# A change to a kernel

A Trainium2 kernel in raw Bass. Each change is traced through the code before it is run; then its result is given, and at the end why.

## The inputs

From the reference program:

~~~python
D_MODEL = 1024
BATCH = 1
SEQ = 1024
DEPTH = 1
GLA_HEADS = 4
GLA_DK = 64
GLA_DV = 128
GLA_KEY_W = GLA_HEADS * GLA_DK
GLA_VAL_W = GLA_HEADS * GLA_DV
GLA_GATE_RANK = 16
GLA_GATE_NORMALIZER = 16.0
GLA_CHUNK = 64
POOL_GROUPS = 4
POOL_WINDOWS = (2, 4, 8, 16)
POOL_W = D_MODEL // 2
POOL_GW = POOL_W // POOL_GROUPS
IN_WIDTHS = (GLA_KEY_W, GLA_KEY_W, GLA_VAL_W, GLA_VAL_W, GLA_GATE_RANK, POOL_W, D_MODEL, D_MODEL)
D_IN = sum(IN_WIDTHS)
N_GROUPS = 4
EXPERTS_PER_GROUP = 8
N_EXPERTS = N_GROUPS * EXPERTS_PER_GROUP
TOP_K_IN_GROUP = 2
D_EXPERT = 256
MOE_BLOCK = 128
NORM_EPS = 1e-6
MIX_WIDTH = D_MODEL
CONV_WIDTH = MIX_WIDTH // 2
ATTN_HEADS = 8
HEAD_DIM = (MIX_WIDTH - CONV_WIDTH) // ATTN_HEADS
ATTN_WIDTH = ATTN_HEADS * HEAD_DIM
CONV_K = 3
DILATED_CONFIGS = ((128, 1), (512, 4), (2048, 16))
Q_BLOCK = 128
NUM_BUCKETS = 32
MAX_DISTANCE = 1024
EPS = 1e-6
NEG = -1e30
_drawn_inputs = setup_inputs
def setup_inputs(seed=0):
    out = dict(first_inputs(seed))
    for name, value in second_inputs(seed + 1).items():
        if name != "x":
            out[name + "_2"] = value
    return out
def setup_inputs(seed=0):
    import zlib
    import numpy as np
    out = dict(_drawn_inputs(seed))
    spreads = {}
    factors = {'b_router_group': 7.763,
     'b_router_expert': 3.416,
     'conv_b_2': 8.0,
     'q_norm_w_2': 8.0,
     'k_norm_w_2': 8.0,
     'rel_bias_2': 3.091}
    for name, (base, spread) in spreads.items():
        noise = np.random.default_rng([zlib.crc32(name.encode()), seed]).standard_normal(out[name].shape)
        drawn = base * np.exp(spread * noise) if base else spread * noise
        out[name] = __import__('jax').numpy.asarray(drawn.astype(out[name].dtype))
    for name, factor in factors.items():
        out[name] = (out[name] * factor).astype(out[name].dtype)
    return out
~~~

## The kernel

This version passes the check below. Parts that the changes do not touch are left out, as marked.

~~~python
import numpy as np
import concourse.bass as bass
from concourse import mybir
F32 = mybir.dt.float32
F32R = mybir.dt.float32r
BF16 = mybir.dt.bfloat16
I32 = mybir.dt.int32
U32 = mybir.dt.uint32
ALU = mybir.AluOpType
ACTF = mybir.ActivationFunctionType
AX_X = mybir.AxisListType.X
P = 128
T = 1024
D = 1024
NT = T // P
KC = D // P
EPS = 1e-6
NEG = -1e30
NE = 32
NOV = 15
ROWS = (NE + NOV) * P
NGA = 384
NGB = 512
KB = 1024
def constants():
# ... lines 26 to 33 left out
    inv = np.zeros((4, 16), np.float32)
    for g in range(4):
        inv[g] = 1.0 / np.minimum(np.arange(16) + 1.0, float(2 << g))
    c["inv"] = np.broadcast_to(inv.reshape(1, 64), (P, 64))
    c["iota32"] = np.broadcast_to(np.arange(32, dtype=np.float32), (P, 32))
    c["base"] = np.broadcast_to(np.arange(32, dtype=np.float32) * 128.0, (P, 32))
    c["tok"] = (p[:, None] + 128.0 * np.arange(8)[None, :]).astype(np.float32)
    order = ["ident", "cumtri", "blk", "upper", "ones", "inv", "iota32", "base", "tok"]
    at, n = {}, 0
    for k in order:
        at[k] = (n, c[k].shape[1])
# ... lines 45 to 47 left out
    def bucket(rel):
        n = np.abs(rel)
        nf = np.maximum(n, 1).astype(np.float32)
        large = 8 + (np.log(nf / np.float32(8)) / np.float32(np.log(1024 / 8)) * np.float32(8)).astype(np.int32)
        return np.where(rel > 0, 16, 0) + np.where(n < 8, n, np.minimum(large, 15))
    da = np.arange(NGA) - 191
    m = np.arange(NGB) - 255
    mult = np.concatenate([(np.abs(da) <= 64).astype(int), (np.abs(m) <= 64).astype(int) + (m % 4 == 0)])
# ... lines 56 to 62 left out
class Sem:
    def __init__(self, nc, name):
        self.s = nc.alloc_semaphore(name)
        self.n = 0
class Build:
    def __init__(self, nc):
        self.nc = nc
        self.pe, self.act, self.dve, self.pool, self.sp = nc.tensor, nc.scalar, nc.vector, nc.gpsimd, nc.sync
        self.engines = [self.pe, self.act, self.dve, self.pool, self.sp]
        self.sem = {k: Sem(nc, "s_" + k) for k in ("pe", "act", "dve", "pool")}
        self.memo = {}
        self.dsem = {}
        self.base = (nc.sbuf_base + 31) // 32 * 32
        self.psum = nc.alloc_psum_tensor("ps", [P, 8, 512], F32)
        self.free = [[] for _ in range(8)]
        self.nbank = 0
        self.kept = set()
    def sb(self, name, shape, dt, off):
        return self.nc.alloc_sbuf_tensor_at(name, shape, dt, offset=self.base + off)
    def wait(self, eng, *toks):
        for t in toks:
            if t is None:
                continue
            if isinstance(t, list):
                self.wait(eng, *t)
                continue
            s, v = t
            key = (id(eng), id(s))
            if self.memo.get(key, 0) < v:
                eng.wait_ge(s.s, v)
                self.memo[key] = v
    def inc(self, ins, s, d=1):
        ins.then_inc(s.s, d)
        s.n += d
        return (s, s.n)
    def P(self, ins):
        return self.inc(ins, self.sem["pe"])
    def A(self, ins):
        return self.inc(ins, self.sem["act"])
    def V(self, ins):
        return self.inc(ins, self.sem["dve"])
    def G(self, ins):
        return self.inc(ins, self.sem["pool"])
    def dma(self, eng, slot, out, in_, **kw):
        if slot not in self.dsem:
            self.dsem[slot] = Sem(self.nc, "d_" + slot)
        return self.inc(eng.dma_start(out, in_, **kw), self.dsem[slot], 16)
    def banks(self, n):
        while self.nbank % 8 + n > 8 or any(self.nbank % 8 + j in self.kept for j in range(n)):
            self.nbank += 1
        b = self.nbank % 8
        self.nbank += n
        for j in range(b, b + n):
            self.wait(self.pe, self.free[j])
            self.free[j] = []
        return b
    def release(self, b, n, *toks):
        for j in range(b, b + n):
            self.free[j] = self.free[j] + list(toks)
    def barrier(self, engines=None):
        toks = [(s, s.n) for s in self.sem.values() if s.n]
        for e in engines or self.engines:
            self.wait(e, toks)
def fa(ap, dims):
    return bass.AP(ap.tensor, ap.offset, [list(ap.ap[0])] + [list(d) for d in dims])
class Stream:
    def __init__(self, b, name, tiles, raw, hi, lo, guard=()):
        self.b, self.tiles, self.name = b, tiles, name
        self.raw = [b.sb(f"{name}_raw{i}", [P, 8, 256], F32, o) for i, o in enumerate(raw)]
        self.hi = [b.sb(f"{name}_hi{i}", [P, 8, 256], F32R, o) for i, o in enumerate(hi)]
        self.lo = [b.sb(f"{name}_lo{i}", [P, 8, 256], F32R, o) for i, o in enumerate(lo)]
        self.guard = list(guard)
        self.loaded, self.split_tok, self.used = {}, {}, {}
        self.nl = self.ns = 0
    def load(self):
        i = self.nl
        if i >= len(self.tiles):
            return
        self.nl += 1
        b, n = self.b, len(self.raw)
        b.wait(b.sp, self.guard if i == 0 else None, self.split_tok.get(i - n))
        toks = []
        for j, (k0, k1, c0, c1, src) in enumerate(self.tiles[i]):
            toks.append(b.dma(b.sp, f"{self.name}{i % n}_{j}", self.raw[i % n][:, k0:k1, c0:c1], src))
        self.loaded[i] = toks
    def split(self):
        i = self.ns
        if i >= len(self.tiles):
            return
        self.ns += 1
        b, n, m = self.b, len(self.raw), len(self.hi)
        kk = max(t[1] for t in self.tiles[i])
        cc = max(t[3] for t in self.tiles[i])
        raw, hi, lo = self.raw[i % n][:, 0:kk, 0:cc], self.hi[i % m][:, 0:kk, 0:cc], self.lo[i % m][:, 0:kk, 0:cc]
        b.wait(b.act, self.loaded[i], self.used.get(i - m))
        ta = b.A(b.act.activation(hi, raw, ACTF.Copy))
        b.wait(b.dve, self.loaded[i], self.used.get(i - m), ta)
        tv = b.V(b.dve.tensor_tensor(lo, raw, hi, ALU.subtract))
        self.split_tok[i] = [ta, tv]
    def ahead(self, i):
        while self.ns < min(i + 2, len(self.tiles)):
            self.split()
            self.load()
    def parts(self, i):
        m = len(self.hi)
        return self.hi[i % m], self.lo[i % m]
def col_tile(w, c0, width=256):
    src = w[:, c0:c0 + width].rearrange("(k p) n -> p k n", p=P)
    return [(0, src.shape[1], 0, width, src)]
def build(nc, a, out, meta):
    at = meta
    b = Build(nc)
    pe, act, dve, pool, sp = b.pe, b.act, b.dve, b.pool, b.sp
    ps = b.psum
    wait = b.wait
    ncst = a["c_table"].shape[1]
    cst = b.sb("cst", [P, ncst], F32, 0)
# ... lines 180 to 182 left out
    upb = b.sb("upb", [P, P], BF16, o)
    o += 256
    oneb = b.sb("oneb", [P, P], BF16, o)
# ... lines 186 to 196 left out
    assert o <= 15 * KB
    def cs(name):
        n, w = at[name]
        return cst[:, n:n + w]
    ident = cs("ident")
    t_c = [b.dma(act, "cst", cst[:], a["c_table"]), b.dma(act, "cmask", cmask[:], a["c_mask"])]
# ... lines 203 to 216 left out
    def dram(name, shape, dt=F32):
        return nc.dram_tensor(name, shape, dt).ap()
    sgd = dram("sgd", [2 * D, T])
    h2d = dram("h2d", [T, D])
    tab = dram("tab", [ROWS, 1])
    yd = dram("yd", [ROWS, D])
    gad = dram("gad", [8, NGA + NGB])
    x3d = dram("x3d", [T, D])
# ... lines 225 to 227 left out
    def rstd_chain(ss, n, scale):
        wait(dve, (b.sem["act"], b.sem["act"].n), (b.sem["dve"], b.sem["dve"].n))
        t = b.V(dve.tensor_scalar(ss, ss, scale, EPS, ALU.mult, ALU.add))
        wait(dve, t)
        t = b.V(dve.reciprocal(ss, ss))
        wait(act, t)
        return b.A(act.activation(ss, ss, ACTF.Sqrt))
# ... lines 235 to 259 left out
    zt = b.sb("zt", [P, D], F32, 203 * KB + 512)
    t_z = b.G(pool.memset(zt[:], 0.0))
    wait(pool, t_z)
    t_tab0 = b.dma(pool, "tab0", tab.rearrange("(b p) n -> b (p n)", p=P), zt[0:NE + NOV, 0:P])
    for j in range(NOV):
        t_yz = b.dma(pool, "yz", yd[(NE + j) * P:(NE + j + 1) * P, :], zt[:])
    def split_evac(src, hi, lo, *toks):
        wait(act, *toks)
        ta = b.A(act.activation(hi, src, ACTF.Copy))
        wait(dve, *toks, ta)
        tv = b.V(dve.tensor_tensor(lo, src, hi, ALU.subtract))
        return ta, tv
    tsq = []
    for i in range(NT):
        wait(act, t_x[i], tsq[i - 2] if i >= 2 else None)
        s2 = xs[i % 2]
        tsq.append(b.A(act.activation(s2[:], xt[i][:], ACTF.Square, accum_out=stat[:, i:i + 1])))
# ... lines 277 to 280 left out
    t_up = []
    wait(dve, t_c)
    t_up.append(b.V(dve.tensor_copy(upb[:], cs("upper"))))
    t_up.append(b.V(dve.tensor_copy(oneb[:], cs("ones"))))
    wait(pe, t_c)
    tr_free = [None, None]
    for i in range(NT):
# ... lines 288 to 296 left out
        ta, tv = split_evac(src, hhi[:, :, i * P:(i + 1) * P], hlo[:, :, i * P:(i + 1) * P], t)
# ... lines 298 to 302 left out
    def mm3_channels(W, c0, H, kk, k0=0, koff=0):
        bk = b.banks(2)
        (whi, wlo), (xhi, xlo) = W, H
        for k in range(kk):
            for j, (w, x) in enumerate(((whi, xhi), (whi, xlo), (wlo, xhi))):
                for half in range(2):
                    last = pe.matmul(ps[:, bk + half, :], w[:, k0 + k, c0:c0 + P],
                                     x[:, koff + k, half * 512:(half + 1) * 512],
                                     start=(k == 0 and j == 0), stop=(k == kk - 1 and j == 2))
        return bk, b.P(last)
    def mm3_tokens(W, lhs):
        bk = b.banks(1)
        for k in range(KC):
            for j, (x, w) in enumerate(((0, 0), (0, 1), (1, 0))):
                last = pe.matmul(ps[:, bk, 0:256], lhs(x, k), W[w][:, k, :],
                                 start=(k == 0 and j == 0), stop=(k == KC - 1 and j == 2))
        return bk, b.P(last)
    H1 = (hhi, hlo)
    def wait_parts(i):
        wait(pe, st.split_tok[i])
    n = 0
    t_uT, t_q, t_k, t_v, t_rg = [], [], [], [], []
    for tt in range(2):
# ... lines 326 to 409 left out
        last = pe.matmul(ps[:, zb + i // 2, (i % 2) * 256:(i % 2) * 256 + 256], alow[0:17, i * P:(i + 1) * P], wa[0:17, :],
                         start=True, stop=True)
# ... lines 412 to 472 left out
        def inc_at(c, hp):
            col = ((c - 4 * c4) // 2) * 256 + hp * P
            return ib + c % 2, col
# ... lines 476 to 501 left out
    def scores(i):
# ... lines 503 to 507 left out
        t = b.P(last)
        wait(dve, t, t_stz, st_free[i % 2], t_c)
        m = fa(cmask[:], [(0, 2), (1, P)])
        for hl in range(2):
# ... lines 512 to 517 left out
        def o_(h, lo=0, hi=P):
            return ps[lo:hi, ob + h % 2, (h // 2) * P:(h // 2 + 1) * P]
# ... lines 520 to 543 left out
    def gla_turn(i, t):
        tb = b.banks(1)
        wait(pe, t)
        for h in range(4):
            last = pe.transpose(ps[:, tb, h * P:(h + 1) * P], osc[i % 2][:, h * P:(h + 1) * P], ident)
        t = b.P(last)
        os_free[i % 2] = t
        ta, tv = split_evac(ps[:, tb, :].rearrange("p (h t) -> p h t", h=4), ohi[:, :, i * P:(i + 1) * P],
                            olo[:, :, i * P:(i + 1) * P], t)
        b.release(tb, 1, ta, tv)
        t_oT.extend([ta, tv])
# ... lines 555 to 569 left out
    for w in (uT[0], uT[1], uT[2], uT[3], pbuf[0], pbuf[1]):
        t = b.V(dve.memset(w[:, 0:16], 0.0))
    wait(dve, t, t_uT, t_c, t_small)
    dfree = [None, None]
    t_mix = []
    for g in range(4):
        cur = uT[g]
# ... lines 577 to 599 left out
        ta = b.A(act.activation(mhi[:, g, :], src, ACTF.Copy, scale=vecs[:, g:g + 1]))
# ... lines 601 to 609 left out
    def sg_load(m):
        for s in range(2):
            wait(sp, sgfree.get(m - 2), t_sg[m + 8 * s])
            t_sgl[m, s] = b.dma(sp, f"sgl{s}{m % 2}", sg[s][m % 2][:], sgd[(m + 8 * s) * P:(m + 8 * s + 1) * P, :])
# ... lines 614 to 620 left out
    for tt in range(4):
# ... lines 622 to 649 left out
    t_P2 = t2
# ... lines 651 to 653 left out
    h2T = [b.sb(f"h2T{i}", [P, KC, P], F32, 87 * KB + i * 4 * KB) for i in range(2)]
    g2b = b.sb("g2b", [P, D], F32, 201 * KB)
    wr = b.sb("wr", [P, KC, 36], F32, 205 * KB)
    pers = 10 * KB
    dsti = b.sb("dsti", [P, NT, 2], I32, pers)
    wgt = b.sb("wgt", [P, NT, 2], F32, pers + 64)
    rowi = b.sb("rowi", [P, NE + NOV], I32, pers + 128)
    rowt = b.sb("rowt", [NE + NOV, P], F32, pers + 384)
    ovi = b.sb("ovi", [1, 32], I32, pers + 1024)
    brb = b.sb("brb", [P, 36], F32, pers + 1280)
    wait(sp, t_P2)
    t_xr = [b.dma(sp, f"xr{i}", x1[:, i, :], a["x"][i * P:(i + 1) * P, :]) for i in range(NT)]
    wo.split()
# ... lines 667 to 671 left out
    t_wr = [b.dma(sp, "wr", wr[:], a["w_router"].rearrange("(k p) n -> p k n", p=P)),
            b.dma(sp, "brb", brb[:], a["b_router"].partition_broadcast(P)),
            b.dma(sp, "g2b", g2b[:], a["norm2_g"].partition_broadcast(P))]
    t_wo = wo.split_tok[3]
    wait(pe, t_g)
    t_x1 = {}
    def out_proj(i, tt):
        wait(pe, wo.split_tok[tt])
        bk, t = mm3_tokens(wo.parts(tt), lambda x, k: (ghi, glo)[x][:, k, i * P:(i + 1) * P])
        wait(dve, t, t_xr[i])
        dst = x1[:, i, tt * 256:tt * 256 + 256]
        t_x1[i, tt] = b.V(dve.tensor_tensor(dst, dst, ps[:, bk, 0:256], ALU.add))
        b.release(bk, 1, t_x1[i, tt])
        return t
    lb = b.banks(1)
    b.kept = {lb}
    lg = ps[:, lb, :].rearrange("p (i n) -> p i n", i=NT)
    h2free, hTfree = [None, None], [None, None]
    t_h2d, t_h2 = [], {}
    def h2_norm(i):
        wait(act, [t_x1[i, tt] for tt in range(4)], t_wo, h2free[i % 2])
        b.A(act.activation(h2[i % 2][:], x1[:, i, :], ACTF.Square, accum_out=stat[:, 48 + i:49 + i]))
        t = rstd_chain(stat[:, 48 + i:49 + i], 1, 1.0 / D)
        wait(dve, t, t_wr)
        t_h2[i] = b.V(dve.scalar_tensor_tensor(h2[i % 2][:], x1[:, i, :], stat[:, 48 + i:49 + i], g2b[:], ALU.mult, ALU.mult))
        wait(pool, t_h2[i])
        t_h2d.append(b.dma(pool, f"h2d{i % 2}", h2d[i * P:(i + 1) * P, :], h2[i % 2][:]))
    def h2_turn(i):
        bk = b.banks(2)
        wait(pe, t_h2[i])
        for k in range(KC):
            last = pe.transpose(ps[:, bk + k // 4, (k % 4) * P:(k % 4 + 1) * P], h2[i % 2][:, k * P:(k + 1) * P], ident)
        t = b.P(last)
        h2free[i % 2] = [t, t_h2d[i]]
        wait(act, t, hTfree[i % 2])
        ta = b.A(act.activation(h2T[i % 2][:], ps[:, bk:bk + 2, :].rearrange("p b (k t) -> p (b k) t", t=P), ACTF.Copy))
        b.release(bk, 2, ta)
        return ta
    def h2_logits(i, ta):
        wait(pe, ta, t_wr)
        for k in range(KC):
            last = pe.matmul(lg[:, i, 0:36], h2T[i % 2][:, k, :], wr[:, k, :], start=(k == 0), stop=(k == KC - 1))
        hTfree[i % 2] = b.P(last)
    for i in range(NT):
        out_proj(i, 0)
    turned = {}
    for i in range(NT + 2):
        if 0 <= i - 1 < NT:
            turned[i - 1] = h2_turn(i - 1)
        if i < NT:
            for tt in range(1, 4):
                t_P3 = out_proj(i, tt)
            h2_norm(i)
        if 0 <= i - 1 < NT:
            h2_logits(i - 1, turned[i - 1])
    t_lg = hTfree[(NT - 1) % 2]
    worder = [("g", 0), ("u", 0), ("g", 1), ("u", 1)]
    for e in range(NE):
        if e + 2 < NE:
            worder += [("g", e + 2), ("u", e + 2)]
# ... lines 732 to 734 left out
    def w_view(kind, w):
        if kind == "d":
            return w.rearrange("(p j) (q n) -> p (j q) n", j=2, n=256)
        return w.rearrange("(p k) n -> p k n", p=P)
    ew = Stream(b, "wE", [[(0, 8, 0, 256, w_view(k, wsrc[k][e]))] for k, e in worder], [(169 + 8 * i) * KB for i in range(4)],
                [(105 + 16 * i) * KB for i in range(4)] + [89 * KB], [(113 + 16 * i) * KB for i in range(4)] + [97 * KB])
    ew.guard = [t_P3]
    ew.used.update({i - 5: t_P3 for i in range(5)})
    for _ in range(4):
        ew.load()
    ro = 47 * KB
    def rt(name, shape, dt=F32):
        nonlocal ro
        nb = 4
        for s in shape[1:]:
            nb *= s
        x = b.sb(name, shape, dt, ro)
        ro += (nb + 31) // 32 * 32
        assert ro <= 79 * KB
        return x
    for e in (act, dve, pool):
        wait(e, t_P3, t_yz, t_tab0)
    L = rt("L", [P, NT, 36])
    G8 = rt("G8", [P, NT, 8])
    M8 = rt("M8", [P, NT, 8])
    X8 = rt("X8", [P, NT, 8], U32)
    gi = rt("gi", [P, NT])
    gx = rt("gx", [P, NT, 4])
    gp = rt("gp", [P, NT])
    ohg = rt("ohg", [P, NT, 4])
    es = rt("es", [P, NT, 8])
    et = rt("et", [P, NT, 8])
    m8 = rt("m8", [P, NT, 8])
    x8 = rt("x8", [P, NT, 8], U32)
    xf = rt("xf", [P, NT, 8])
    e12 = rt("e12", [P, 2, NT])
    O12 = [rt(f"O{j}", [P, NT, 32]) for j in range(2)]
    Mb = rt("Mb", [P, NT, 32], BF16)
    rk = rt("rk", [P, NT, 32])
    pf = rt("pf", [P, NT + 1, 32])
    ci = rt("ci", [P, 32], I32)
    sc = [rt(f"sc{j}", [P, 64]) for j in range(2)]
    ov = rt("ov", [P, 32])
    obs = rt("obs", [P, 32])
    r12 = rt("r12", [P, 2, NT])
    q12 = rt("q12", [P, 2, NT])
    tmp = h2T[0][:].rearrange("p k t -> p (k t)")[:, 0:256].rearrange("p (i n) -> p i n", i=NT)
    be = rt("be", [1, 16, 32])
    bf = rt("bf", [1, 32])
    def V(ins):
        t = b.V(ins)
        wait(dve, t)
        return t
    wait(dve, t_lg, t_wr)
    V(dve.tensor_tensor(L[:], lg[:, :, 0:36], fa(brb[:], [(0, NT), (1, 36)]), ALU.add))
    b.release(lb, 1, (b.sem["dve"], b.sem["dve"].n))
    b.kept = set()
    V(dve.memset(G8[:], -3.0e38))
    V(dve.tensor_copy(G8[:, :, 0:4], L[:, :, 0:4]))
    for i in range(NT):
        V(dve.max(M8[:, i, :], G8[:, i, :]))
        V(dve.max_index(X8[:, i, :], M8[:, i, :], G8[:, i, :]))
    V(dve.tensor_copy(gi[:], X8[:, :, 0]))
    t = V(dve.tensor_tensor(gx[:], L[:, :, 0:4], fa(M8[:], [(8, NT), (0, 4)]), ALU.subtract))
    wait(act, t)
    t = b.A(act.activation(gx[:], gx[:], ACTF.Exp))
    V(dve.tensor_tensor(ohg[:], fa(cs("iota32"), [(0, NT), (1, 4)]), fa(gi[:], [(1, NT), (0, 4)]), ALU.is_equal))
    for g in range(4):
        d = es if g == 0 else et
        V(dve.tensor_tensor(d[:], L[:, :, 4 + 8 * g:12 + 8 * g], fa(ohg[:, :, g:g + 1], [(4, NT), (0, 8)]), ALU.mult))
        if g:
            V(dve.tensor_tensor(es[:], es[:], et[:], ALU.add))
    for i in range(NT):
        V(dve.max(m8[:, i, :], es[:, i, :]))
        V(dve.max_index(x8[:, i, :], m8[:, i, :], es[:, i, :]))
    V(dve.tensor_copy(xf[:], x8[:]))
    for j in range(2):
        V(dve.scalar_tensor_tensor(e12[:, j, :], gi[:], 8.0, xf[:, :, j], ALU.mult, ALU.add))
        V(dve.tensor_tensor(O12[j][:], fa(cs("iota32"), [(0, NT), (1, 32)]), fa(e12[:, j, :], [(1, NT), (0, 32)]), ALU.is_equal))
    t_M = V(dve.tensor_tensor(Mb[:], O12[0][:], O12[1][:], ALU.add))
    wait(pe, t_M, t_up)
    rb = b.banks(2)
    pe.matmul(ps[:, rb, 0:256], upb[:], Mb[:].rearrange("p i n -> p (i n)"), start=True, stop=True)
    t_rk = b.P(pe.matmul(ps[:, rb + 1, 0:256], oneb[:], Mb[:].rearrange("p i n -> p (i n)"), start=True, stop=True))
    wait(dve, t)
    V(dve.tensor_reduce(gp[:], gx[:], AX_X, ALU.add))
    V(dve.reciprocal(gp[:], gp[:]))
    t = V(dve.tensor_tensor(q12[:, 1, :], m8[:, :, 1], m8[:, :, 0], ALU.subtract))
    wait(act, t)
    t = b.A(act.activation(q12[:, 1, :], q12[:, 1, :], ACTF.Exp))
    wait(dve, t)
    V(dve.tensor_scalar(q12[:, 0, :], q12[:, 1, :], 1.0, None, ALU.add))
    V(dve.reciprocal(q12[:, 0, :], q12[:, 0, :]))
    V(dve.tensor_tensor(wgt[:, :, 0], q12[:, 0, :], gp[:], ALU.mult))
    t_wgt = V(dve.tensor_tensor(wgt[:, :, 1], wgt[:, :, 0], q12[:, 1, :], ALU.mult))
    wait(dve, t_rk)
    V(dve.memset(pf[:, 0, :], 0.0))
    tot = ps[:, rb + 1, 0:256].rearrange("p (i n) -> p i n", i=NT)
    for i in range(NT):
        V(dve.tensor_tensor(pf[:, i + 1, :], pf[:, i, :], tot[:, i, :], ALU.add))
    t = V(dve.tensor_tensor(rk[:], ps[:, rb, 0:256].rearrange("p (i n) -> p i n", i=NT), pf[:, 0:NT, :], ALU.add))
    b.release(rb, 2, t)
    V(dve.tensor_scalar(ov[:], pf[:, NT, :], 1.0, -1.0, ALU.mult, ALU.add))
    V(dve.tensor_copy(ci[:], ov[:]))
    V(dve.tensor_scalar(ci[:], ci[:], 7, None, ALU.arith_shift_right))
    V(dve.tensor_copy(ov[:], ci[:]))
    V(dve.tensor_scalar(ov[:], ov[:], 0.0, None, ALU.max))
    for j in range(2):
        V(dve.memset(sc[j][:], 0.0))
    V(dve.tensor_copy(sc[0][:, 32:64], ov[:]))
    cur = 0
    for s in range(5):
        V(dve.tensor_tensor(sc[1 - cur][:, 32:64], sc[cur][:, 32:64], sc[cur][:, 32 - (1 << s):64 - (1 << s)], ALU.add))
        cur = 1 - cur
    incl = sc[cur][:, 32:64]
    V(dve.tensor_tensor(obs[:], incl, ov[:], ALU.subtract))
    V(dve.tensor_scalar(obs[:], obs[:], 128.0, float(NE * P - P), ALU.mult, ALU.add))
    V(dve.tensor_tensor(obs[:], obs[:], cs("base"), ALU.subtract))
    for j in range(2):
        V(dve.tensor_tensor(tmp, O12[j][:], rk[:], ALU.mult))
        V(dve.tensor_reduce(r12[:, j, :], tmp, AX_X, ALU.add))
        V(dve.tensor_tensor(tmp, O12[j][:], fa(obs[:], [(0, NT), (1, 32)]), ALU.mult))
        V(dve.tensor_reduce(q12[:, j, :], tmp, AX_X, ALU.add))
    rf, qf2, ef = (x[:].rearrange("p j i -> p (j i)") for x in (r12, q12, e12))
    V(dve.scalar_tensor_tensor(qf2, rf, 128.0, qf2, ALU.is_ge, ALU.mult))
    V(dve.tensor_tensor(rf, rf, qf2, ALU.add))
    V(dve.scalar_tensor_tensor(rf, ef, 128.0, rf, ALU.mult, ALU.add))
    t_dst = V(dve.tensor_copy(dsti[:], r12[:].rearrange("p j i -> p i j")))
    i1 = sc[cur][0:1, 32:64]
    V(dve.tensor_tensor(be[:], fa(i1, [(0, 16), (1, 32)]), fa(cst[0:1, at["iota32"][0]:at["iota32"][0] + 16], [(1, 16), (0, 32)]),
                        ALU.is_le))
    V(dve.tensor_reduce(bf[:, 0:16], be[:], AX_X, ALU.add))
    V(dve.tensor_scalar(bf[:, 0:16], bf[:, 0:16], float(NE - 1), None, ALU.min))
    V(dve.tensor_copy(ovi[:, 0:16], bf[:, 0:16]))
    t_ov = V(dve.tensor_copy(ovi[:, 16:17], i1[:, 31:32]))
    ew.used[-1] = [t_P3, t_dst]
    for _ in range(4):
        ew.split()
        ew.load()
    wait(pool, t_dst, t_tab0, t_c)
    tokc = cs("tok")
    t_sc = []
    for i in range(NT):
        for j in range(2):
            sl = f"sc{2 * i + j}"
            ins = pool.indirect_dma_start(tab, bass.IndirectOffsetOnAxis(dsti[:, i, j:j + 1], 0), tokc[:, i:i + 1], None)
            if sl not in b.dsem:
                b.dsem[sl] = Sem(nc, "d_" + sl)
            t_sc.append(b.inc(ins, b.dsem[sl], 16))
    wait(sp, t_sc)
    t_rt = b.dma(sp, "rowt", rowt[:], tab.rearrange("(b p) n -> b (p n)", p=P))
    wait(pe, t_rt)
    tb = b.banks(1)
    t = b.P(pe.transpose(ps[:, tb, 0:NE + NOV], rowt[:], ident[0:NE + NOV, 0:NE + NOV]))
    wait(dve, t)
    t_row = b.V(dve.tensor_copy(rowi[:], ps[:, tb, 0:NE + NOV]))
    b.release(tb, 1, t_row)
    xg = [b.sb(f"xg{i}", [P, D], F32, 47 * KB + i * 4 * KB) for i in range(3)]
    xT = [[b.sb(f"xT{x}{i}", [P, KC, P], F32R, 59 * KB + (2 * i + x) * 4 * KB) for x in range(2)] for i in range(2)]
    ya = [b.sb(f"ya{i}", [P, D], F32, 75 * KB + i * 4 * KB) for i in range(2)]
    sgm = [b.sb(f"sgm{i}", [P, 256], F32, 83 * KB + i * KB) for i in range(2)]
    aT = [[b.sb(f"aT{x}{i}", [P, 2, P], F32R, 85 * KB + (2 * i + x) * KB) for x in range(2)] for i in range(2)]
    for e in (act, dve, pool, sp):
        wait(e, t_row, t_lg, t_ov)
    wait(pool, t_sc)
    t_f = {k: None for k in ("xg0", "xg1", "xg2", "xT0", "xT1", "ya0", "ya1", "sgm0", "sgm1", "aT0", "aT1",
                             "bx", "bg0", "bg1", "ba", "bd")}
    t_xg, t_xT, t_up2, t_act, t_aT = {}, {}, {}, {}, {}
    TERMS = ((0, 0), (0, 1), (1, 0))
    def e_gather(nb, row):
        s = nb % 3
        wait(pool, t_f[f"xg{s}"], t_row, t_h2d)
        ins = pool.indirect_dma_start(xg[s][:], None, h2d, bass.IndirectOffsetOnAxis(rowi[:, row:row + 1], 0))
        key = f"{b.tag}xg{s}"
        if key not in b.dsem:
            b.dsem[key] = Sem(nc, "d_" + key)
        t_xg[nb] = b.inc(ins, b.dsem[key], 16)
    def e_turn(nb):
        s, q = nb % 3, nb % 2
        wait(pe, t_xg[nb], t_f["bx"])
        v = xg[s][:].rearrange("p (d k) -> p k d", k=KC)
        for k in range(KC):
            last = pe.transpose(ps[:, k // 4, (k % 4) * P:(k % 4 + 1) * P], v[:, k, :], ident)
        t = b.P(last)
        t_f[f"xg{s}"] = t
        wait(act, t_f[f"xT{q}"])
        src = ps[:, 0:2, :].rearrange("p b (k t) -> p (b k) t", t=P)
        t_xT[nb] = t_f["bx"] = list(split_evac(src, xT[q][0][:], xT[q][1][:], t))
    def e_up(nb, parts, toks, done):
        q = nb % 2
        wait(pe, t_xT[nb], t_f[f"bg{q}"])
        for s in range(2):
            wait(pe, toks[s])
            for k in range(KC):
                for j, (x, w) in enumerate(TERMS):
                    last = pe.matmul(ps[:, 2 + q, s * 256:s * 256 + 256], xT[q][x][:, k, :], parts[s][w][:, k, :],
                                     start=(k == 0 and j == 0), stop=(k == KC - 1 and j == 2))
            t = b.P(last)
            done(s, t)
        t_f[f"xT{q}"] = t_up2[nb] = t
    def e_gate(nb):
        q = nb % 2
        wait(act, t_up2[nb], t_f[f"sgm{q}"])
        ta = b.A(act.activation(sgm[q][:], ps[:, 2 + q, 0:256], ACTF.Silu))
        wait(dve, ta)
        t_act[nb] = t_f[f"bg{q}"] = b.V(dve.tensor_tensor(sgm[q][:], sgm[q][:], ps[:, 2 + q, 256:512], ALU.mult))
    def e_act(nb):
        q = nb % 2
        wait(pe, t_act[nb], t_f["ba"])
        v = sgm[q][:].rearrange("p (f j) -> p j f", j=2)
        for j in range(2):
            last = pe.transpose(ps[:, 4, j * P:(j + 1) * P], v[:, j, :], ident)
        t = b.P(last)
        t_f[f"sgm{q}"] = t
        wait(act, t_f[f"aT{q}"])
        t_aT[nb] = t_f["ba"] = list(split_evac(ps[:, 4, 0:256].rearrange("p (j t) -> p j t", j=2), aT[q][0][:], aT[q][1][:], t))
    def e_down(nb, parts, tok, row0):
        q = nb % 2
        wait(pe, t_aT[nb], t_f["bd"], tok)
        wv = [x[:].rearrange("p (j h q) n -> p j h (q n)", j=2, h=2) for x in parts]
        for half in range(2):
# ... lines 956 to 963 left out
        ta = b.A(act.activation(ya[q][:, 0:512], ps[:, 5, :], ACTF.Copy))
# ... lines 965 to 969 left out
    def main_up(e):
        ids = [wat["g", e], wat["u", e]]
        def done(s, t):
            ew.used[ids[s]] = t
        e_up(e, [ew.parts(i) for i in ids], [ew.split_tok[i] for i in ids], done)
    def main_down(e):
        i = wat["d", e]
        ew.used[i] = e_down(e, ew.parts(i), ew.split_tok[i], e * P)
# ... lines 978 to 987 left out
        for _ in range(3):
# ... lines 989 to 1003 left out
    for e in b.engines:
        wait(e, t_y, t_ov)
    nov = nc.values_load(ovi[0:1, 16:17], min_val=0, max_val=NOV)
    main_sem, main_memo = b.sem, dict(b.memo)
    b.sem = {k: Sem(nc, "o_" + k) for k in main_sem}
# ... lines 1009 to 1031 left out
    b.sem, b.memo, b.tag = main_sem, main_memo, ""
# ... lines 1033 to 1051 left out
    def y_gather(i):
        for j in range(2):
            wait(pool, yfree.get(i - 2), t_dst)
            ins = pool.indirect_dma_start(yg[j][i % 2][:], None, yd, bass.IndirectOffsetOnAxis(dsti[:, i, j:j + 1], 0))
            key = f"yg{j}{i % 2}"
            if key not in b.dsem:
                b.dsem[key] = Sem(nc, "d_" + key)
            t_yg[i, j] = b.inc(ins, b.dsem[key], 16)
# ... lines 1060 to 1063 left out
    for i in range(NT):
        for j in range(2):
            wait(dve, t_yg[i, j], t_wgt)
            t = b.V(dve.scalar_tensor_tensor(x1[:, i, :], yg[j][i % 2][:], wgt[:, i, j:j + 1], x1[:, i, :], ALU.mult, ALU.add))
            wait(dve, t)
        yfree[i] = t
        wait(act, t, (b.sem["act"], b.sem["act"].n - 1))
        b.A(act.activation(hs[i % 2][:], x1[:, i, :], ACTF.Square, accum_out=stat[:, 64 + i:65 + i]))
        if i + 2 < NT:
# ... lines 1073 to 1077 left out
    for i in range(NT):
        t = b.V(dve.scalar_tensor_tensor(x1[:, i, :], x1[:, i, :], stat[:, 64 + i:65 + i], gfb[:], ALU.mult, ALU.mult))
        wait(act, t, (b.sem["act"], b.sem["act"].n - 1))
        b.A(act.activation(hs[i % 2][:], x1[:, i, :], ACTF.Square, accum_out=stat[:, 72 + i:73 + i]))
        wait(pool, t)
# ... lines 1083 to 1095 left out
        ta, tv = split_evac(src, khi[:, :, i * P:(i + 1) * P], klo[:, :, i * P:(i + 1) * P], t)
# ... lines 1097 to 1132 left out
    for c in range(4):
# ... lines 1134 to 1156 left out
        n += 1
        wait(act, t2, (b.sem["dve"], b.sem["dve"].n))
        t = b.A(act.activation(sz[:], ps[:, bz:bz + 2, :].rearrange("p b t -> p (b t)"), ACTF.Silu))
        b.release(bz, 2, t)
# ... lines 1161 to 1163 left out
        ta, tv = split_evac(cz[:], yh[:], yl[:], t)
# ... lines 1165 to 1168 left out
    for which in range(2):
        for tt in range(2):
# ... lines 1171 to 1231 left out
    PT = [b.sb(f"PT{i}", [P, 512], F32, 57 * KB + i * 2 * KB) for i in range(4)]
# ... lines 1233 to 1266 left out
    def z_load(blk):
        wait(sp, zfree.get(blk - 2))
        t_zr[blk] = b.dma(sp, f"zr{blk % 2}", zr[blk % 2][:],
                            bass.AP(zd.tensor, blk * P * 512, [[512, 4], [2048, 32], [1, 512]]))
    def a_scores(u):
        blk, h = units[u]
# ... lines 1273 to 1281 left out
        sl = u % 4
# ... lines 1283 to 1293 left out
        s, sl = u % 2, u % 4
# ... lines 1295 to 1307 left out
        blk, h = units[u]
        sl, ob = u % 4, 5 + blk % 2
# ... lines 1310 to 1359 left out
    NU = len(units)
# ... lines 1361 to 1383 left out
    for tt in range(4):
# ... lines 1385 to 1387 left out
            def lhs(x, k):
                s = slice(i * P, (i + 1) * P)
                return yc[:, x, k, s] if k < 4 else (ath, atl)[x][:, k - 4, s]
# ... lines 1391 to 1400 left out
_W = ["norm1_g", "w_in", "w_alpha_up", "b_alpha", "gla_norm_g", "w_gla_branch", "pool_w", "pool_scale", "w_pool_branch", "w_out",
      "norm2_g", "w_exp_gate", "w_exp_up", "w_exp_down"]
_V = ["norm_f_g"]
_S = ["norm_w_2", "w_in_2", "conv_w_2", "conv_b_2", "q_norm_w_2", "k_norm_w_2", "rel_bias_2", "w_out_2"]
def arrays_of(inputs):
    at, table, mask, onehot, extra = constants()
# ... lines 1407 to 1418 left out
def program(nc, at, arr):
    a = {}
    for k, v in arr.items():
        a[k] = nc.dram_tensor("in_" + k, v.shape, mybir.dt.from_np(v.dtype), kind="ExternalInput").ap()
    out = nc.dram_tensor("out_0", [T, D], F32, kind="ExternalOutput").ap()
    build(nc, a, out, at)
def kernel(**inputs):
    import concourse.bacc as bacc
    from concourse.bass_utils import run_bass_kernel_spmd as run
    at, arr = arrays_of({k: np.asarray(v) for k, v in inputs.items()})
    nc = bacc.Bacc("TRN2", target_bir_lowering=False, num_devices=1)
    program(nc, at, arr)
    r = run(nc, [{"in_" + k: v for k, v in arr.items()}], core_ids=[0])
    return r.results[0]["out_0"].reshape(1, T, D)
~~~

## The check

Each version is built for the chip and then run in the instruction-level simulator with its race detector on. The run must end, and the outputs must be finite and agree with the reference within bounds. A version can fail by a data race, a semaphore race, a deadlock, NaN or inf, wrong values, a read of memory that it has not written, or a refusal by the build. The simulator fills memory that was never written with NaN and refuses most reads of bytes that still belong to an earlier tile.

## Change 1, to the kernel above

~~~diff
--- before.py
+++ after.py
@@ -35,10 +35,10 @@
     for g in range(4):
         inv[g] = 1.0 / np.minimum(np.arange(16) + 1.0, float(2 << g))
     c["inv"] = np.broadcast_to(inv.reshape(1, 64), (P, 64))
-    c["iota32"] = np.broadcast_to(np.arange(32, dtype=np.float32), (P, 32))
+    c["iota"] = np.broadcast_to(np.arange(P, dtype=np.float32), (P, P))
     c["base"] = np.broadcast_to(np.arange(32, dtype=np.float32) * 128.0, (P, 32))
     c["tok"] = (p[:, None] + 128.0 * np.arange(8)[None, :]).astype(np.float32)
-    order = ["ident", "cumtri", "blk", "upper", "ones", "inv", "iota32", "base", "tok"]
+    order = ["ident", "cumtri", "blk", "upper", "ones", "inv", "iota", "base", "tok"]
     at, n = {}, 0
     for k in order:
         at[k] = (n, c[k].shape[1])
@@ -218,7 +218,6 @@
         return nc.dram_tensor(name, shape, dt).ap()
     sgd = dram("sgd", [2 * D, T])
     h2d = dram("h2d", [T, D])
-    tab = dram("tab", [ROWS, 1])
     yd = dram("yd", [ROWS, D])
     gad = dram("gad", [8, NGA + NGB])
     x3d = dram("x3d", [T, D])
@@ -260,7 +259,6 @@
     zt = b.sb("zt", [P, D], F32, 203 * KB + 512)
     t_z = b.G(pool.memset(zt[:], 0.0))
     wait(pool, t_z)
-    t_tab0 = b.dma(pool, "tab0", tab.rearrange("(b p) n -> b (p n)", p=P), zt[0:NE + NOV, 0:P])
     for j in range(NOV):
         t_yz = b.dma(pool, "yz", yd[(NE + j) * P:(NE + j + 1) * P, :], zt[:])
     def split_evac(src, hi, lo, *toks):
@@ -658,7 +656,6 @@
     dsti = b.sb("dsti", [P, NT, 2], I32, pers)
     wgt = b.sb("wgt", [P, NT, 2], F32, pers + 64)
     rowi = b.sb("rowi", [P, NE + NOV], I32, pers + 128)
-    rowt = b.sb("rowt", [NE + NOV, P], F32, pers + 384)
     ovi = b.sb("ovi", [1, 32], I32, pers + 1024)
     brb = b.sb("brb", [P, 36], F32, pers + 1280)
     wait(sp, t_P2)
@@ -712,19 +709,99 @@
         for k in range(KC):
             last = pe.matmul(lg[:, i, 0:36], h2T[i % 2][:, k, :], wr[:, k, :], start=(k == 0), stop=(k == KC - 1))
         hTfree[i % 2] = b.P(last)
+    ro = 193 * KB
+    def rt(name, shape, dt=F32):
+        nonlocal ro
+        nb = 4
+        for s in shape[1:]:
+            nb *= s
+        x = b.sb(name, shape, dt, ro)
+        ro += (nb + 31) // 32 * 32
+        assert ro <= 201 * KB or 47 * KB <= ro <= 79 * KB, ro
+        return x
+    L = rt("L", [P, NT, 36])
+    G8 = rt("G8", [P, NT, 8])
+    M8 = rt("M8", [P, NT, 8])
+    X8 = rt("X8", [P, NT, 8], U32)
+    gi = rt("gi", [P, NT])
+    gx = rt("gx", [P, NT, 4])
+    gp = rt("gp", [P, NT])
+    ohg = rt("ohg", [P, NT, 4])
+    es = rt("es", [P, NT, 8])
+    m8 = rt("m8", [P, NT, 8])
+    x8 = rt("x8", [P, NT, 8], U32)
+    xf = rt("xf", [P, NT, 8])
+    e12 = rt("e12", [P, 2, NT])
+    w12 = rt("w12", [P, 2, NT])
+    O12 = [rt(f"O{j}", [P, NT, 32]) for j in range(2)]
+    Mb = rt("Mb", [P, NT, 32], BF16)
+    Cb = rt("Cb", [P, NT + 1, 32], BF16)
+    ro = 47 * KB
+    tmp = [rt(f"tmp{j}", [P, NT, 32])[:] for j in range(2)]
+    ovk = rt("ovk", [P, 32, 8])
+    sc = [rt(f"sc{j}", [P, 64]) for j in range(3)]
+    obs = rt("obs", [P, 32])
+    r12 = rt("r12", [P, 2, NT])
+    q12 = rt("q12", [P, 2, NT])
+    bk_i = rt("bk_i", [P, 2, 2 * NT], I32)
+    bk_f = rt("bk_f", [P, 2, 2 * NT])
+    inrow = rt("inrow", [P, 2 * NT, P])
+    inblk = rt("inblk", [P, 2 * NT, NE + NOV])
+    be = rt("be", [1, 16, 32])
+    bf = rt("bf", [1, 32])
+    t_ex = []
+    def V(ins):
+        t = b.V(ins)
+        wait(dve, t)
+        return t
+    wait(dve, t_P2)
+    V(dve.memset(G8[:], -3.0e38))
+    V(dve.memset(Cb[:, 0, :], 0.0))
+    def route(i):
+        wait(dve, hTfree[i % 2], t_wr)
+        V(dve.tensor_tensor(L[:, i, :], lg[:, i, 0:36], brb[:], ALU.add))
+        V(dve.tensor_copy(G8[:, i, 0:4], L[:, i, 0:4]))
+        V(dve.max(M8[:, i, :], G8[:, i, :]))
+        t = b.V(dve.tensor_tensor(gx[:, i, :], L[:, i, 0:4], fa(M8[:, i, 0:1], [(0, 4)]), ALU.subtract))
+        V(dve.max_index(X8[:, i, :], M8[:, i, :], G8[:, i, :]))
+        wait(act, t)
+        t_ex.append(b.A(act.activation(gx[:, i, :], gx[:, i, :], ACTF.Exp, accum_out=gp[:, i:i + 1])))
+        V(dve.tensor_copy(gi[:, i:i + 1], X8[:, i, 0:1]))
+        V(dve.tensor_scalar(ohg[:, i, :], cs("iota")[:, 0:4], gi[:, i:i + 1], None, ALU.is_equal))
+        V(dve.tensor_scalar(es[:, i, :], L[:, i, 4:12], ohg[:, i, 0:1], None, ALU.mult))
+        for g in range(1, 4):
+            V(dve.scalar_tensor_tensor(es[:, i, :], L[:, i, 4 + 8 * g:12 + 8 * g], ohg[:, i, g:g + 1], es[:, i, :], ALU.mult, ALU.add))
+        V(dve.max(m8[:, i, :], es[:, i, :]))
+        t = b.V(dve.tensor_tensor(w12[:, 1, i:i + 1], m8[:, i, 1:2], m8[:, i, 0:1], ALU.subtract))
+        V(dve.max_index(x8[:, i, :], m8[:, i, :], es[:, i, :]))
+        wait(act, t)
+        t_ex.append(b.A(act.activation(w12[:, 1, i:i + 1], w12[:, 1, i:i + 1], ACTF.Exp)))
+        V(dve.tensor_copy(xf[:, i, 0:2], x8[:, i, 0:2]))
+        V(dve.scalar_tensor_tensor(e12[:, :, i], fa(gi[:, i:i + 1], [(0, 2)]), 8.0, xf[:, i, 0:2], ALU.mult, ALU.add))
+        for j in range(2):
+            t = b.V(dve.tensor_scalar(O12[j][:, i, :], cs("iota")[:, 0:32], e12[:, j, i:i + 1], None, ALU.is_equal))
+        wait(dve, t)
+        V(dve.tensor_tensor(Mb[:, i, :], O12[0][:, i, :], O12[1][:, i, :], ALU.add))
+        return V(dve.tensor_tensor(Cb[:, i + 1, :], Cb[:, i, :], Mb[:, i, :], ALU.add))
     for i in range(NT):
         out_proj(i, 0)
-    turned = {}
-    for i in range(NT + 2):
-        if 0 <= i - 1 < NT:
-            turned[i - 1] = h2_turn(i - 1)
+    for i in range(NT + 1):
         if i < NT:
-            for tt in range(1, 4):
-                t_P3 = out_proj(i, tt)
+            out_proj(i, 1)
+            out_proj(i, 2)
+        if i > 0:
+            t = h2_turn(i - 1)
+        if i < NT:
+            t_P3 = out_proj(i, 3)
+        if i > 0:
+            h2_logits(i - 1, t)
+        if i < NT:
             h2_norm(i)
-        if 0 <= i - 1 < NT:
-            h2_logits(i - 1, turned[i - 1])
+        if i > 0:
+            t_M = route(i - 1)
     t_lg = hTfree[(NT - 1) % 2]
+    b.release(lb, 1, t_M)
+    b.kept = set()
     worder = [("g", 0), ("u", 0), ("g", 1), ("u", 1)]
     for e in range(NE):
         if e + 2 < NE:
@@ -742,126 +819,73 @@
     ew.used.update({i - 5: t_P3 for i in range(5)})
     for _ in range(4):
         ew.load()
-    ro = 47 * KB
-    def rt(name, shape, dt=F32):
-        nonlocal ro
-        nb = 4
-        for s in shape[1:]:
-            nb *= s
-        x = b.sb(name, shape, dt, ro)
-        ro += (nb + 31) // 32 * 32
-        assert ro <= 79 * KB
-        return x
-    for e in (act, dve, pool):
-        wait(e, t_P3, t_yz, t_tab0)
-    L = rt("L", [P, NT, 36])
-    G8 = rt("G8", [P, NT, 8])
-    M8 = rt("M8", [P, NT, 8])
-    X8 = rt("X8", [P, NT, 8], U32)
-    gi = rt("gi", [P, NT])
-    gx = rt("gx", [P, NT, 4])
-    gp = rt("gp", [P, NT])
-    ohg = rt("ohg", [P, NT, 4])
-    es = rt("es", [P, NT, 8])
-    et = rt("et", [P, NT, 8])
-    m8 = rt("m8", [P, NT, 8])
-    x8 = rt("x8", [P, NT, 8], U32)
-    xf = rt("xf", [P, NT, 8])
-    e12 = rt("e12", [P, 2, NT])
-    O12 = [rt(f"O{j}", [P, NT, 32]) for j in range(2)]
-    Mb = rt("Mb", [P, NT, 32], BF16)
-    rk = rt("rk", [P, NT, 32])
-    pf = rt("pf", [P, NT + 1, 32])
-    ci = rt("ci", [P, 32], I32)
-    sc = [rt(f"sc{j}", [P, 64]) for j in range(2)]
-    ov = rt("ov", [P, 32])
-    obs = rt("obs", [P, 32])
-    r12 = rt("r12", [P, 2, NT])
-    q12 = rt("q12", [P, 2, NT])
-    tmp = h2T[0][:].rearrange("p k t -> p (k t)")[:, 0:256].rearrange("p (i n) -> p i n", i=NT)
-    be = rt("be", [1, 16, 32])
-    bf = rt("bf", [1, 32])
-    def V(ins):
-        t = b.V(ins)
-        wait(dve, t)
-        return t
-    wait(dve, t_lg, t_wr)
-    V(dve.tensor_tensor(L[:], lg[:, :, 0:36], fa(brb[:], [(0, NT), (1, 36)]), ALU.add))
-    b.release(lb, 1, (b.sem["dve"], b.sem["dve"].n))
-    b.kept = set()
-    V(dve.memset(G8[:], -3.0e38))
-    V(dve.tensor_copy(G8[:, :, 0:4], L[:, :, 0:4]))
-    for i in range(NT):
-        V(dve.max(M8[:, i, :], G8[:, i, :]))
-        V(dve.max_index(X8[:, i, :], M8[:, i, :], G8[:, i, :]))
-    V(dve.tensor_copy(gi[:], X8[:, :, 0]))
-    t = V(dve.tensor_tensor(gx[:], L[:, :, 0:4], fa(M8[:], [(8, NT), (0, 4)]), ALU.subtract))
-    wait(act, t)
-    t = b.A(act.activation(gx[:], gx[:], ACTF.Exp))
-    V(dve.tensor_tensor(ohg[:], fa(cs("iota32"), [(0, NT), (1, 4)]), fa(gi[:], [(1, NT), (0, 4)]), ALU.is_equal))
-    for g in range(4):
-        d = es if g == 0 else et
-        V(dve.tensor_tensor(d[:], L[:, :, 4 + 8 * g:12 + 8 * g], fa(ohg[:, :, g:g + 1], [(4, NT), (0, 8)]), ALU.mult))
-        if g:
-            V(dve.tensor_tensor(es[:], es[:], et[:], ALU.add))
-    for i in range(NT):
-        V(dve.max(m8[:, i, :], es[:, i, :]))
-        V(dve.max_index(x8[:, i, :], m8[:, i, :], es[:, i, :]))
-    V(dve.tensor_copy(xf[:], x8[:]))
-    for j in range(2):
-        V(dve.scalar_tensor_tensor(e12[:, j, :], gi[:], 8.0, xf[:, :, j], ALU.mult, ALU.add))
-        V(dve.tensor_tensor(O12[j][:], fa(cs("iota32"), [(0, NT), (1, 32)]), fa(e12[:, j, :], [(1, NT), (0, 32)]), ALU.is_equal))
-    t_M = V(dve.tensor_tensor(Mb[:], O12[0][:], O12[1][:], ALU.add))
     wait(pe, t_M, t_up)
-    rb = b.banks(2)
-    pe.matmul(ps[:, rb, 0:256], upb[:], Mb[:].rearrange("p i n -> p (i n)"), start=True, stop=True)
-    t_rk = b.P(pe.matmul(ps[:, rb + 1, 0:256], oneb[:], Mb[:].rearrange("p i n -> p (i n)"), start=True, stop=True))
-    wait(dve, t)
-    V(dve.tensor_reduce(gp[:], gx[:], AX_X, ALU.add))
-    V(dve.reciprocal(gp[:], gp[:]))
-    t = V(dve.tensor_tensor(q12[:, 1, :], m8[:, :, 1], m8[:, :, 0], ALU.subtract))
-    wait(act, t)
-    t = b.A(act.activation(q12[:, 1, :], q12[:, 1, :], ACTF.Exp))
-    wait(dve, t)
-    V(dve.tensor_scalar(q12[:, 0, :], q12[:, 1, :], 1.0, None, ALU.add))
-    V(dve.reciprocal(q12[:, 0, :], q12[:, 0, :]))
-    V(dve.tensor_tensor(wgt[:, :, 0], q12[:, 0, :], gp[:], ALU.mult))
-    t_wgt = V(dve.tensor_tensor(wgt[:, :, 1], wgt[:, :, 0], q12[:, 1, :], ALU.mult))
-    wait(dve, t_rk)
-    V(dve.memset(pf[:, 0, :], 0.0))
-    tot = ps[:, rb + 1, 0:256].rearrange("p (i n) -> p i n", i=NT)
-    for i in range(NT):
-        V(dve.tensor_tensor(pf[:, i + 1, :], pf[:, i, :], tot[:, i, :], ALU.add))
-    t = V(dve.tensor_tensor(rk[:], ps[:, rb, 0:256].rearrange("p (i n) -> p i n", i=NT), pf[:, 0:NT, :], ALU.add))
-    b.release(rb, 2, t)
-    V(dve.tensor_scalar(ov[:], pf[:, NT, :], 1.0, -1.0, ALU.mult, ALU.add))
-    V(dve.tensor_copy(ci[:], ov[:]))
-    V(dve.tensor_scalar(ci[:], ci[:], 7, None, ALU.arith_shift_right))
-    V(dve.tensor_copy(ov[:], ci[:]))
-    V(dve.tensor_scalar(ov[:], ov[:], 0.0, None, ALU.max))
-    for j in range(2):
-        V(dve.memset(sc[j][:], 0.0))
-    V(dve.tensor_copy(sc[0][:, 32:64], ov[:]))
+    rb = b.banks(1)
+    Mf, Cf = Mb[:].rearrange("p i n -> p (i n)"), Cb[:].rearrange("p i n -> p (i n)")
+    pe.matmul(ps[:, rb, 0:256], upb[:], Mf, start=True, stop=False)
+    pe.matmul(ps[:, rb, 0:256], oneb[:], Cf[:, 0:256], start=False, stop=True)
+    t_rk = b.P(pe.matmul(ps[:, rb, 256:288], oneb[:], Cf[:, 256:288], start=True, stop=True))
+    t = b.V(dve.memset(sc[0][:], 0.0))
+    t = b.V(dve.memset(sc[1][:], 0.0))
+    wait(dve, t_rk, t)
+    V0 = lambda ins: b.V(ins)
+    ta = V0(dve.tensor_tensor(ovk[:], fa(ps[:, rb, 256:288], [(1, 32), (0, 8)]),
+                              fa(cst[:, at["base"][0] + 1:at["base"][0] + 9], [(0, 32), (1, 8)]), ALU.is_gt))
+    rk = ps[:, rb, 0:256].rearrange("p (i n) -> p i n", i=NT)
+    tm = [V0(dve.tensor_tensor(tmp[j], O12[j][:], rk, ALU.mult)) for j in range(2)]
+    b.release(rb, 1, ta, tm[1])
+    wait(dve, ta)
+    ta = V0(dve.tensor_reduce(sc[0][:, 32:64], ovk[:], AX_X, ALU.add))
+    wait(dve, tm)
+    tr = V0(dve.tensor_reduce(r12[:, 0, :], tmp[0], AX_X, ALU.add))
+    wait(dve, ta)
     cur = 0
+    ov = sc[2]
+    t_ovc = V0(dve.tensor_copy(ov[:, 32:64], sc[0][:, 32:64]))
     for s in range(5):
-        V(dve.tensor_tensor(sc[1 - cur][:, 32:64], sc[cur][:, 32:64], sc[cur][:, 32 - (1 << s):64 - (1 << s)], ALU.add))
+        ta = V0(dve.tensor_tensor(sc[1 - cur][:, 32:64], sc[cur][:, 32:64], sc[cur][:, 32 - (1 << s):64 - (1 << s)], ALU.add))
+        if s == 0:
+            tr = V0(dve.tensor_reduce(r12[:, 1, :], tmp[1], AX_X, ALU.add))
+        wait(dve, ta, t_ovc)
         cur = 1 - cur
     incl = sc[cur][:, 32:64]
-    V(dve.tensor_tensor(obs[:], incl, ov[:], ALU.subtract))
+    V(dve.tensor_tensor(obs[:], incl, ov[:, 32:64], ALU.subtract))
     V(dve.tensor_scalar(obs[:], obs[:], 128.0, float(NE * P - P), ALU.mult, ALU.add))
     V(dve.tensor_tensor(obs[:], obs[:], cs("base"), ALU.subtract))
+    wait(dve, tr)
+    tm = [V0(dve.tensor_tensor(tmp[j], O12[j][:], fa(obs[:], [(0, NT), (1, 32)]), ALU.mult)) for j in range(2)]
     for j in range(2):
-        V(dve.tensor_tensor(tmp, O12[j][:], rk[:], ALU.mult))
-        V(dve.tensor_reduce(r12[:, j, :], tmp, AX_X, ALU.add))
-        V(dve.tensor_tensor(tmp, O12[j][:], fa(obs[:], [(0, NT), (1, 32)]), ALU.mult))
-        V(dve.tensor_reduce(q12[:, j, :], tmp, AX_X, ALU.add))
+        wait(dve, tm[j])
+        t = V0(dve.tensor_reduce(q12[:, j, :], tmp[j], AX_X, ALU.add))
+    wait(dve, t)
     rf, qf2, ef = (x[:].rearrange("p j i -> p (j i)") for x in (r12, q12, e12))
     V(dve.scalar_tensor_tensor(qf2, rf, 128.0, qf2, ALU.is_ge, ALU.mult))
     V(dve.tensor_tensor(rf, rf, qf2, ALU.add))
     V(dve.scalar_tensor_tensor(rf, ef, 128.0, rf, ALU.mult, ALU.add))
     t_dst = V(dve.tensor_copy(dsti[:], r12[:].rearrange("p j i -> p i j")))
+    df_ = dsti[:].rearrange("p i j -> p (i j)")
+    V0(dve.tensor_scalar(bk_i[:, 0, :], df_, 7, None, ALU.arith_shift_right))
+    V(dve.tensor_scalar(bk_i[:, 1, :], df_, 127, None, ALU.bitwise_and))
+    V(dve.tensor_copy(bk_f[:], bk_i[:]))
+    tb = b.banks(1)
+    for n_ in range(2 * NT):
+        V0(dve.tensor_scalar(inrow[:, n_, :], cs("iota"), bk_f[:, 1, n_:n_ + 1], None, ALU.is_equal))
+        t = V0(dve.tensor_scalar(inblk[:, n_, :], cs("iota")[:, 0:NE + NOV], bk_f[:, 0, n_:n_ + 1], cs("tok")[:, n_ // 2:n_ // 2 + 1],
+                                 ALU.is_equal, ALU.mult))
+        wait(pe, t)
+        last = pe.matmul(ps[:, tb, 0:NE + NOV], inrow[:, n_, :], inblk[:, n_, :], start=(n_ == 0), stop=(n_ == 2 * NT - 1))
+    t = b.P(last)
+    wait(dve, t)
+    t_row = b.V(dve.tensor_copy(rowi[:], ps[:, tb, 0:NE + NOV]))
+    b.release(tb, 1, t_row)
+    wait(dve, t_ex)
+    V0(dve.reciprocal(gp[:], gp[:]))
+    V(dve.tensor_scalar(w12[:, 0, :], w12[:, 1, :], 1.0, None, ALU.add))
+    V(dve.reciprocal(w12[:, 0, :], w12[:, 0, :]))
+    V(dve.tensor_tensor(wgt[:, :, 0], w12[:, 0, :], gp[:], ALU.mult))
+    t_wgt = V(dve.tensor_tensor(wgt[:, :, 1], wgt[:, :, 0], w12[:, 1, :], ALU.mult))
     i1 = sc[cur][0:1, 32:64]
-    V(dve.tensor_tensor(be[:], fa(i1, [(0, 16), (1, 32)]), fa(cst[0:1, at["iota32"][0]:at["iota32"][0] + 16], [(1, 16), (0, 32)]),
+    V(dve.tensor_tensor(be[:], fa(i1, [(0, 16), (1, 32)]), fa(cst[0:1, at["iota"][0]:at["iota"][0] + 16], [(1, 16), (0, 32)]),
                         ALU.is_le))
     V(dve.tensor_reduce(bf[:, 0:16], be[:], AX_X, ALU.add))
     V(dve.tensor_scalar(bf[:, 0:16], bf[:, 0:16], float(NE - 1), None, ALU.min))
@@ -871,24 +895,6 @@
     for _ in range(4):
         ew.split()
         ew.load()
-    wait(pool, t_dst, t_tab0, t_c)
-    tokc = cs("tok")
-    t_sc = []
-    for i in range(NT):
-        for j in range(2):
-            sl = f"sc{2 * i + j}"
-            ins = pool.indirect_dma_start(tab, bass.IndirectOffsetOnAxis(dsti[:, i, j:j + 1], 0), tokc[:, i:i + 1], None)
-            if sl not in b.dsem:
-                b.dsem[sl] = Sem(nc, "d_" + sl)
-            t_sc.append(b.inc(ins, b.dsem[sl], 16))
-    wait(sp, t_sc)
-    t_rt = b.dma(sp, "rowt", rowt[:], tab.rearrange("(b p) n -> b (p n)", p=P))
-    wait(pe, t_rt)
-    tb = b.banks(1)
-    t = b.P(pe.transpose(ps[:, tb, 0:NE + NOV], rowt[:], ident[0:NE + NOV, 0:NE + NOV]))
-    wait(dve, t)
-    t_row = b.V(dve.tensor_copy(rowi[:], ps[:, tb, 0:NE + NOV]))
-    b.release(tb, 1, t_row)
     xg = [b.sb(f"xg{i}", [P, D], F32, 47 * KB + i * 4 * KB) for i in range(3)]
     xT = [[b.sb(f"xT{x}{i}", [P, KC, P], F32R, 59 * KB + (2 * i + x) * 4 * KB) for x in range(2)] for i in range(2)]
     ya = [b.sb(f"ya{i}", [P, D], F32, 75 * KB + i * 4 * KB) for i in range(2)]
@@ -896,7 +902,6 @@
     aT = [[b.sb(f"aT{x}{i}", [P, 2, P], F32R, 85 * KB + (2 * i + x) * KB) for x in range(2)] for i in range(2)]
     for e in (act, dve, pool, sp):
         wait(e, t_row, t_lg, t_ov)
-    wait(pool, t_sc)
     t_f = {k: None for k in ("xg0", "xg1", "xg2", "xT0", "xT1", "ya0", "ya1", "sgm0", "sgm1", "aT0", "aT1",
                              "bx", "bg0", "bg1", "ba", "bd")}
     t_xg, t_xT, t_up2, t_act, t_aT = {}, {}, {}, {}, {}
~~~

### Trace

1. Hunks in order.
 - Constants: `iota32` (32 columns) becomes `iota` (128 columns).
 - DRAM `tab`, its `t_tab0` fill and the SBUF `rowt` are removed.
 - Routing buffers `L` to `Cb` move to `ro = 193 * KB`, and scratch from `tmp` on sits at 47 KB. A per-tile `route(i)` on DVE/ACT is added, reading bank `lb`. The projection loop is reordered.
 - After the loop: `lb` is released on `t_M`, and the old rt block goes, with `wait(e, t_P3, t_yz, t_tab0)` on ACT, DVE and Pool.
 - Rank matmuls go into one bank `rb`. Overflow counts come from `ovk`. The row table is built by 16 one-hot matmuls into `tb`, and weights are computed afterwards.
 - The indirect scatter through `tab`, its semaphores and `wait(pool, t_sc)` are removed.

2. Constants. `cs("iota")` is 128 wide, and uses take `[:, 0:4]`, `[:, 0:32]`, `[:, 0:47]` or all 128. The table grows 96 columns, 384 bytes. `assert o <= 15 * KB` guards that, but the intermediate allocations are left out, so the total cannot be formed. The array order follows `order`. No fault is shown.

3. Size of the 193 KB region, in bytes: `L` 1152, `G8`, `M8`, `X8` 768, `gi` 32, `gx` 128, `gp` 32, `ohg` 128, `es`, `m8`, `x8`, `xf` 1024, `e12` and `w12` 128, `O12` 2048, `Mb` 1024 (counted at 4 bytes), `Cb` 1152. The sum is 7616, below 8192, so the assert holds. Offsets run from 193 KB to just under 200.5 KB. `O12[0]` starts 3392 bytes in and `Mb` at 5440.

4. Who else writes 193 to 201 KB? The unchanged line `ew = Stream(b, "wE", ..., [(169 + 8 * i) * KB for i in range(4)]` gives raw buffers at 169, 177, 185 and 193 KB. Each is `[P, 8, 256] F32`, 8192 bytes per partition, so raw 3 covers 193 to 201 KB exactly. It is the same region as step 3, and both go through `b.sb`, which adds the same base.

5. When is raw 3 filled? After the loop, `for _ in range(4): ew.load()` is kept. Load 0 does `b.wait(b.sp, self.guard ...)` with `ew.guard = [t_P3]`. Loads 1, 2 and 3 wait on `split_tok.get(-3)`, `get(-2)`, `get(-1)`, all None. Load 3 thus issues `wE3_0` into raw 3 with only `t_P3` behind it. `t_P3` is the PE count of `out_proj(7, 3)`.

6. Which accesses of those bytes come after `t_P3`? At trip i = 7 the order is `out_proj(7, 3)`, `h2_logits(6)`, `h2_norm(7)`, `route(6)`. At i = 8 it is `h2_turn(7)`, `h2_logits(7)`, `route(7)`. `route(7)` writes `L[:, 7, :]`, `O12[j][:, 7, :]`, `Mb[:, 7, :]` and `Cb[:, 8, :]`. Later, PE reads `Mf` and `Cf`, DVE reads `O12[j]` for `tmp[j]` twice, and `e12`, `w12` and `gp` are read after that.

7. Can another SP wait order the load behind these? The SP queue's printed waits before it include `t_P2` and those of `sg_load` and the wo loads. `t_P3` is signalled before `h2_logits(7)`, which `route(7)` waits for through `hTfree[1]`, so the signal cannot imply `route(7)`. No printed wait orders raw 3's DMA against `route(7)` or against the `O12` reads. In the old code the routing buffers sat at 47 to 79 KB, away from raw 3. The suspicion stands: DMA write against DVE writes and DVE, PE and ACT accesses. Even if the DMA landed early, `route` would overwrite the expert weights in raw 3, so no timing is right.

8. Does `ew.split()` order it? The first four splits follow `t_ov`, and `b.wait(b.act, self.loaded[i], ...)` makes ACT wait for the load. That orders only the stream's own reader, after the harm.

9. Bank `lb`. `route(i - 1)` reads `lg[:, i - 1, 0:36]` on DVE, while `h2_logits(i)` writes the same bank on PE. `h2_logits` waits `ta, t_wr`. `ta` descends from `t_h2[i]`, which DVE issues in `h2_norm(i)`, before `route(i - 1)`. Intervening `out_proj(i + 1, ...)` calls wait on bank releases, but those come from earlier DVE adds and ACT copies in a rotation over seven banks, so they need not follow `route(i - 1)`. The Trainium skill's PSUM page says two engines in one bank and quadrant at once collide even at disjoint columns. This is a second possible conflict, dependent on schedule.

10. Rank matmuls. Columns 0:256 take `start=True, stop=False`, then `start=False`. Then 256:288 opens with `start=True` in the same bank. That clears written-bits only after the first group has finished, and the data stays. 288 fp32 columns fit a bank. `Cb` sums up to 7 tiles of 0/1 values, exact in bf16.

11. Overflow count. `at["base"][0] + 1` to `+ 9` holds 128, 256, ..., 1024. Counting `n > 128k` gives 0 for n = 128 and 1 for n = 129, as the old shift did. The prefix scan reads zeros in `sc[0]` and `sc[1]` at 0:32; both memsets are covered by `wait(dve, t_rk, t)`. `ov` is `sc[2]`, written only at 32:64 and read only there. `t_ovc` is waited before `sc[0]` is rewritten at s = 1.

12. One-hot table. For each of 16 assignments, `inrow` is [P,128] and `inblk` [P,47], giving a [128,47] sum of token ids. Empty rows get zero, as the `tab` fill gave. `wait(pe, t)` covers both operands, since `inrow` is the earlier DVE increment. `inrow` takes 8192 bytes and `inblk` 3008, which fit well below 79 KB.

13. Removed waits. `t_yz` is no longer waited for by ACT, DVE and Pool. Whether a wait stands before the overflow writes to `yd` is in left-out lines, so it is not decided. `h2d` reads still wait on `t_h2d`.

14. Weighing. Steps 4 to 7 rest on printed lines and hold on every schedule: the `wE3_0` load writes 193 to 201 KB with no order against `route(7)` and the reads of `O12`, `Mb` and `Cb`. Step 9 adds a possible PSUM conflict of the same kind. Wrong values would follow too, but with the race detector on, the unordered accesses are expected to be reported first. The forecast is a data race.

Verdict before the run: it fails with a data race (chance of passing: 3 in 100).

### Result

The version failed with a data race.

~~~text
RaceCondition: Single-core race (core 0)
WRITE(wE_raw3_5619) without proper synchronization with prior op READ(Cb_4103) which is DVE instruction #419, but this WRITE is only synchronized with DVE instructions through #399. The current op is SDMA packets on HWDGE queue of SP (qSPDynamicHW) engines 0,1,2,3,4,5,6,7,8,9,10,11,12,13,14,15 (#67 on engine 0).
Prior Instruction I-5393 : DVE TensorTensor wait:S[s_dve]>=418 out=[dt.bfloat16@Cb_4103_set+192:[[288, 128], [1, 32]]] in=[dt.bfloat16@Cb_4103_set+160:[[288, 128], [1, 32]], dt.bfloat16@Mb_4102_set+160:[[256, 128], [1, 32]]] op=AluOpType.add  update:S[s_dve]++1
Current Instruction I-5634 :  SP DMACopy out=[dt.float32@wE_raw3_5619_set:[[2048, 128], [1, 2048]]] in=[dt.float32@in_w_exp_up_set+262144:[[2048, 128], [1, 2048]]] queue=qSPDynamicHW mode=Copy oob_is_err=True cce_op=AluOpType.bypass single_packet=False ant_dge_precooked=True  update:S[d_wE3_0]+=16
~~~

## Why change 1 failed

Another version passed the same check. Against the failing version:

~~~diff
--- before.py
+++ after.py
@@ -817,7 +817,7 @@
                 [(105 + 16 * i) * KB for i in range(4)] + [89 * KB], [(113 + 16 * i) * KB for i in range(4)] + [97 * KB])
     ew.guard = [t_P3]
     ew.used.update({i - 5: t_P3 for i in range(5)})
-    for _ in range(4):
+    for _ in range(3):
         ew.load()
     wait(pe, t_M, t_up)
     rb = b.banks(1)
@@ -892,6 +892,8 @@
     V(dve.tensor_copy(ovi[:, 0:16], bf[:, 0:16]))
     t_ov = V(dve.tensor_copy(ovi[:, 16:17], i1[:, 31:32]))
     ew.used[-1] = [t_P3, t_dst]
+    ew.split_tok[-1] = [t_ov]
+    ew.load()
     for _ in range(4):
         ew.split()
         ew.load()
~~~

`for _ in range(4): ew.load()` starts load 3 into `wE_raw3`, placed at `(169 + 8 * i) * KB` with i = 3: 193 to 201 KB. The change put `L` to `Cb` at `ro = 193 * KB`, 7616 bytes inside that buffer.

For load 3, `split_tok.get(i - n)` is `get(-1)`, which is None. SP therefore has only the earlier `self.guard`, `t_P3`, behind it. The message says this orders DVE through #399. DVE #419 reads `Cb` at element 160 (5 × 32) and writes at 192: the last add of `route(5)`. Nothing orders that read against the DMA write. `route(6)`, `route(7)` and the later reads of `O12`, `Mb` and `Cb` are unordered too.

The repair issues three early loads, sets `ew.split_tok[-1] = [t_ov]`, then calls `ew.load()`. `t_ov` follows the DVE uses. DVE had also waited for `t_rk` (PE reads) and `t_ex` (ACT uses). It is a cure.

The rule comes from code and message: a DMA write must be ordered after every earlier user of its bytes, here by a completion wait. The Trainium skill's architecture page calls unsynced concurrent access a real hazard. A chip could lose routing data or expert weights; not run.

The trace in hindsight. Steps 4 to 7 decided it, with the right buffer and missing wait; they stressed `route(7)`, while the reported read is in `route(5)`.

Step 7, "so no timing is right", is false: a load landing after the last routing read leaves both right. Step 14, "Wrong values would follow too", is too strong for the same reason: they could follow.

Step 9 is right that the bank releases need not follow `route(i - 1)`, but its possible conflict, repeated in step 14, is false. In `route(i - 1)` ACT waits for the `gx` subtraction, which follows the `lg` read. The ACT copy of `h2_turn(i)` comes later on that in-order queue, and `h2_logits(i)` waits for its `ta`. The passing version keeps these lines.

Step 10, "sums up to 7 tiles", is false: `Cb[:, 8, :]` sums 8, still exact.

Step 13 rested on left-out lines; the other version's pass reports no fault there.

To carry over. When scratch buffers move to new fixed offsets, list every other buffer over those bytes and check that its first prefetched DMA waits for the last scratch user, especially where a slot lookup such as `split_tok.get(i - n)` returns None on the first trips.
